# A change to a kernel

A Trainium2 kernel in Tile. Each change is traced through the code before it is run; then its result is given, and at the end why.

## The inputs

From the reference program:

~~~python
D_MODEL = 1024
BATCH = 1
SEQ = 512
DEPTH = 2
HEAD_DIM = 64
N_HEADS = D_MODEL // HEAD_DIM
D_FF = 4 * D_MODEL
DECAY_LORA = 64
AAA_LORA = 64
GATE_LORA = 160
N_SHIFT_MIX = 6
BLOCK_Q = 128
N_A_LAYERS = DEPTH // 2
N_B_LAYERS = DEPTH - N_A_LAYERS
NORM_EPS = 1e-6
GN_EPS = 64e-5
DEPTH_2 = 1
M_HEADS = 4
M_HEAD_DIM = 128
M_WIDTH = M_HEADS * M_HEAD_DIM
M_CHUNK = 128
CONV_WIDTH = 4
N_HEADS_2 = 8
N_KV_GROUPS = 2
N_REP = N_HEADS_2 // N_KV_GROUPS
N_HEAD_DIM = 64
N_WIDTH = N_HEADS_2 * N_HEAD_DIM
N_KV_WIDTH = N_KV_GROUPS * N_HEAD_DIM
CMP_BLOCK = 32
CMP_STRIDE = 16
CMP_HIDDEN = 2 * N_HEAD_DIM
SEL_BLOCK = 64
SEL_TOPK = 16
WINDOW = 512
NSA_Q_BLOCK = 64
REL_BUCKETS = 32
REL_MAX_DIST = 1024
N_BRANCH = 2
BRANCH_WIDTH = 512
D_FF_2 = -(-8 * D_MODEL // (3 * 256)) * 256
RMS_EPS = 1e-6
BIG = 1e9
IN_SIZES = (M_WIDTH, M_WIDTH, M_WIDTH, M_WIDTH, M_HEADS, M_HEADS,
            N_WIDTH, 6 * N_KV_WIDTH, 3 * N_HEADS_2, N_BRANCH * D_MODEL)
D_IN_TOTAL = sum(IN_SIZES)
def setup_inputs(seed=0):
    out = dict(first_inputs(seed))
    for name, value in second_inputs(seed + 1).items():
        if name != "x":
            out[name + "_2"] = value
    return out
def setup_inputs(seed=0):
    import zlib
    import numpy as np
    out = dict(_drawn_inputs(seed))
    spreads = {}
    factors = {'rwkv_w1': 8.0,
     'rwkv_w2': 8.0,
     'rwkv_a0': 4.129,
     'rwkv_a1': 4.284,
     'rwkv_a2': 4.305,
     'rwkv_k_k': 4.366,
     'rwkv_k_a': 3.219,
     'rwkv_lnx_w': 3.779,
     'rwkv_lnx_b': 8.0,
     'kv_norm_g': 4.382,
     'k_norm_g': 7.987,
     'attn_norm_g': 8.0,
     'q_norm_g': 8.0,
     'g_norm_mix_2': 7.857,
     'b_in_2': 3.533,
     'g_mlstm_head_2': 33.513,
     'pe_cmp_2': 5.161,
     'g_norm_ffn_2': 13.249,
     'g_final_2': 22.945}
    for name, (base, spread) in spreads.items():
        noise = np.random.default_rng([zlib.crc32(name.encode()), seed]).standard_normal(out[name].shape)
        drawn = base * np.exp(spread * noise) if base else spread * noise
        out[name] = __import__('jax').numpy.asarray(drawn.astype(out[name].dtype))
    for name, factor in factors.items():
        out[name] = (out[name] * factor).astype(out[name].dtype)
    return out
~~~

## The kernel

This version passes the check below. Parts that the changes do not touch are left out, as marked.

~~~python
from contextlib import ExitStack
import numpy as np
import concourse.bass as bass
import concourse.tile as tile
from concourse import mybir
F32 = mybir.dt.float32
F32R = mybir.dt.float32r
I32 = mybir.dt.int32
AF = mybir.ActivationFunctionType
OP = mybir.AluOpType
AX = mybir.AxisListType
PSUM = bass.MemoryType.PSUM
T, D, KT = 512, 1024, 8
NORM_EPS = 1e-6
GN_EPS = 64e-5
HALF = (slice(0, 64), slice(64, 128))
EXP_MHALF = 0.6065306597126334
CONST = {}
def _constants():
    p = np.arange(128)
    parts = {
# ... lines 22 to 32 left out
    at = 0
# ... lines 34 to 37 left out
PV = {}
# ... lines 39 to 50 left out
def _vectors(i):
    cols, at = [], 0
# ... lines 53 to 74 left out
    small = np.zeros((2, 128), np.float32)
# ... lines 76 to 94 left out
def _layout(i):
# ... lines 96 to 102 left out
    g1 = i["rwkv_g1"][0]
# ... lines 104 to 112 left out
    a["kvw"] = _rows(kv[:, :2 * D])
    a["wf"] = _cols(kv[:, 2 * D:], 16)[0]
# ... lines 115 to 118 left out
    kv2 = w[7].reshape(D, 6, 128)
# ... lines 120 to 122 left out
    a["w_kv"] = _cols(kv2[:, [0, 1, 2, 4]].reshape(D, 512))
    a["w_vv"] = _rows(kv2[:, [3, 5]].reshape(D, 256), 256)
    small = np.zeros((D, 96), np.float32)
    small[:, 0:4], small[:, 32:36], small[:, 64:88] = w[4], w[5], w[8]
    a["w_small"] = _cols(small, 96)[0]
# ... lines 128 to 142 left out
class Core:
    def __init__(self, tc, ins):
        self.tc, self.nc, self.ins = tc, tc.nc, ins
        self.st = ExitStack()
        self.lo_n = 0
    def pool(self, name, bufs=1, st=None, **k):
        return (st or self.st).enter_context(self.tc.tile_pool(name=name, bufs=bufs, **k))
    def setup(self):
        nc = self.nc
        self.const = self.pool("const")
        self.nrm = self.pool("nrm", 2)
        self.wst = self.pool("wst", 3)
        self.wsp = self.pool("wsp", 2)
        self.tmp = self.pool("tmp", 7)
        self.mm = self.pool("mm", 4, space=PSUM)
        self.xt = self.const.tile([128, KT, T], F32, name="xt")
        self.vec = self.const.tile(list(self.ins["vec"].shape), F32, name="vec")
        self.cst = self.const.tile(list(self.ins["cst"].shape), F32, name="cst")
    def c(self, name):
        at, n = CONST[name]
        return self.cst[:, at:at + n]
    def v(self, name, k):
        at, _ = PV[name]
# ... lines 166 to 176 stand in the diff
        n = cols // 2
        for eng, s in ((nc.vector, slice(0, n)), (nc.gpsimd, slice(n, cols))):
            eng.tensor_tensor(l[:, s], w[:, s], h[:, s].bitcast(F32), op=OP.subtract)
        return h, l
    def split(self, h, l, src, eng=None):
        nc = self.nc
        nc.scalar.activation(h, src, AF.Copy)
        (eng or nc.vector).tensor_tensor(l, src, h.bitcast(F32), op=OP.subtract)
    def mul3(self, out, a, b, first, last):
        mm = self.nc.tensor.matmul
        mm(out, lhsT=a[0], rhs=b[0], start=first, stop=False)
        mm(out, lhsT=a[0], rhs=b[1], start=False, stop=False)
        mm(out, lhsT=a[1], rhs=b[0], start=False, stop=last)
    def fm(self, w, xs, m=128, base=0):
        p = self.mm.tile([128, T], F32, name="p")
        n = len(xs)
        for k, x in enumerate(xs):
            s = slice(base + k * m, base + (k + 1) * m)
            self.mul3(p[:m], (w[0][:, s], w[1][:, s]), x, k == 0, k == n - 1)
        return p[:m]
    def fms(self, ws, xs, m=128):
        ps = [self.mm.tile([128, T], F32, name="p") for _ in ws]
        n = len(xs)
        for k, x in enumerate(xs):
            s = slice(k * m, (k + 1) * m)
            for p, w in zip(ps, ws):
                self.mul3(p[:m], (w[0][:, s], w[1][:, s]), x, k == 0, k == n - 1)
        return [p[:m] for p in ps]
    def rsqrt(self, y, x, w):
        nc = self.nc
        nc.vector.tensor_scalar(y.bitcast(I32), x.bitcast(I32), 1, None, op0=OP.logical_shift_right)
        nc.vector.tensor_scalar(y.bitcast(I32), y.bitcast(I32), -1.0, float(0x5F3759DF), op0=OP.mult, op1=OP.add)
        for _ in range(3):
# ... lines 210 to 240 stand in the diff
        return self.rms(pool, [self.xt[:, k] for k in range(KT)], col, row)
    def rwkv(self):
        nc, tc, ins = self.nc, self.tc, self.ins
        st = ExitStack()
        self.small = self.pool("small", 2, st=st)
        R = self.pool("rw", st=st)
        V = R.tile([128, KT, T], F32, name="V")
# ... lines 248 to 253 left out
        sr = ExitStack()
        R2 = self.pool("rw2", st=sr)
        AR = R2.tile([128, 8, 8, 2, 64], F32, name="AR")
        H = R2.tile([128, KT, T + 1], F32, name="H")
        sk = ExitStack()
        W0 = self.pool("rwa", st=sk)
        sx = ExitStack()
        X = self.pool("rx", st=sx, side="right")
        XH = X.tile([128, KT, T], F32R, name="XH")
        XL = X.tile([128, KT, T], F32R, name="XL")
        sy = ExitStack()
        Y = self.pool("ry", st=sy, side="right")
        reset = Y.tile([128, T], F32, name="reset")
        sub = reset
        ps = ExitStack()
        sm = self.pool("sm", 4, st=ps, space=PSUM)
        land = [AR[:, k].rearrange("p a b c -> p (a b c)")[:, :T] for k in range(KT)]
# ... lines 271 to 276 left out
        for e, p in enumerate((0, 3, 5)):
            nc.vector.tensor_scalar(om[:, e], mu[p], -1.0, 1.0, op0=OP.mult, op1=OP.add)
        at = PV["w0"][0]
        half = self.vec[:, at:at + 16]
        nc.vector.tensor_scalar(half, half, 0.5, None, op0=OP.mult)
        at = PV["k_a"][0]
        nc.vector.tensor_scalar(kas[:, :8], self.vec[:, at:at + 8], 0.5, None, op0=OP.mult)
        nc.vector.tensor_scalar(kas[:, 8:], self.vec[:, at:at + 8], -0.5, 1.0, op0=OP.mult, op1=OP.add)
        nc.vector.memset(H[:, :, 0:1], 0.0)
        rs = self.t("rs")
        self.ntag = "s"
        for _ in self.rms(sm, land, self.nrm.tile([128, 4], F32, name="col"), rs):
            pass
        xs = [(XH[:, k], XL[:, k]) for k in range(KT)]
        both = (nc.vector, nc.gpsimd)
        c64 = lambda x: x.rearrange("p (c t) -> p c t", t=64)
        def shift(k):
            nc.vector.scalar_tensor_tensor(H[:, k, 1:T + 1], land[k], self.v("rwkv_norm_g", k), rs,
                                           op0=OP.mult, op1=OP.mult)
        def mix(p, eng, ks=range(KT), low=None):
            less = mu[1] if p == 2 else om[:, p // 2]
            for k in ks:
                a = Y.tile([128, T], F32, name="mixa", bufs=3)
                nc.scalar.activation(a, H[:, k, 1:T + 1], AF.Copy, scale=less[:, k:k + 1])
                if eng is nc.vector:
                    eng.scalar_tensor_tensor(a, H[:, k, 0:T], self.v("mu", p * 8 + k), a, op0=OP.mult, op1=OP.add)
                    self.split(XH[:, k], XL[:, k], a, low or both[k % 2])
                else:
                    b = Y.tile([128, T], F32, name="mixa", bufs=3)
                    nc.scalar.activation(b, H[:, k, 0:T], AF.Copy, scale=self.v("mu", p * 8 + k))
                    eng.tensor_tensor(a, a, b, op=OP.add)
                    self.split(XH[:, k], XL[:, k], a, eng)
# ... lines 309 to 312 left out
        for e, p in enumerate((1, 4)):
# ... lines 314 to 325 left out
        wk = [self.chunk(ins["wk"][j]) for j in range(2)]
        outer_w = []
        for x, name in ((gh, "w2"), (gl, "a2")):
            w, x = self.wst.tile([128, 1024], F32, name="w"), x.rearrange("p a t -> p (a t)")
            nc.sync.dma_start(out=w, in_=ins[name].unsqueeze(0).to_broadcast([2, 64, 1024]))
            nc.scalar.activation(x, w, AF.Copy)
            nc.gpsimd.tensor_tensor(x[64:], w[64:], x[64:].bitcast(F32), op=OP.subtract)
            outer_w.append(x)
        inner = [sm.tile([128, T], F32, name="s") for _ in range(2)]
        for k in range(KT):
# ... lines 336 to 338 left out
            s = slice(128 * k, 128 * k + 128)
            for p, w in zip(inner, wa_parts):
                self.mul3(p, (w[0][:, s], w[1][:, s]), (h, l), k == 0, k == KT - 1)
        sk.close()
        sk = ExitStack()
        KB = self.pool("rk", st=sk).tile([128, 8, 8, 2, 64], F32, name="KB")
        mix(2, nc.vector, range(4), nc.vector)
        wa = self.t("wa")
# ... lines 347 to 362 stand in the diff
            x = wa[hs]
            if j == 0:
                nc.scalar.activation(x, x, AF.Tanh)
            h, l = self.t("th_h", dt=F32R), self.t("th_l", dt=F32R)[:64]
            nc.scalar.activation(h[:64], x, AF.Copy)
            nc.scalar.activation(h[64:], x, AF.Copy)
            nc.vector.tensor_tensor(l, x, h[hs].bitcast(F32), op=OP.subtract)
            def product(m):
                p = sm.tile([128, T], F32, name="s")
                s = slice(m * 128, m * 128 + 128)
                nc.tensor.matmul(p, lhsT=ws[:, s], rhs=h, start=True, stop=False)
                nc.tensor.matmul(p, lhsT=ws[:64, s], rhs=l, start=False, stop=True)
                return p
            return product
        def weigh(m):
            E, R, a, f = AR[:, m, :, 0, :], AR[:, m, :, 1, :], self.t("a"), self.t("f")
            K, B, L = KB[:, m, :, 0, :], KB[:, m, :, 1, :], self.t("L")
            nc.scalar.activation(L, w2(m), AF.Tanh, scale=0.5, bias=half[:, m:m + 1])
            nc.scalar.activation(a, a2(m), AF.Tanh, scale=0.5, bias=half[:, 8 + m:9 + m])
            nc.gpsimd.tensor_scalar(L, L, -0.5 * EXP_MHALF, -0.5 * EXP_MHALF, op0=OP.mult, op1=OP.add)
            nc.vector.tensor_tensor_scan(L, reset, L, 0.0, op0=OP.mult, op1=OP.add)
            nc.scalar.activation(B, c64(L), AF.Exp, scale=-1.0)
            nc.scalar.activation(R, c64(L), AF.Exp)
# ... lines 386 to 402 stand in the diff
        def rooted(m):
            x = self.t("nx")
            x, w = (x[:, 16 * i:16 * i + 16].rearrange("p (m i o) -> p m i o", i=4, o=2) for i in (0, 1))
            nc.vector.tensor_scalar(x, ss[:, m:m + 2], 1e-24, None, op0=OP.max)
            self.rsqrt(rn[:, m:m + 2], x, w)
        def normed(m):
            n = sm.tile([128, T], F32, name="s")
            for i in range(4):
                for o in range(2):
                    nc.tensor.matmul(n[o * 64:o * 64 + 64, i * 128:i * 128 + 128],
                                     lhsT=rn[:, m, i, o:o + 1].to_broadcast([128, 64]),
                                     rhs=self.c("ident"), start=True, stop=True)
            kk3, E, B = c64(V[:, m]), AR[:, m, :, 0, :], KB[:, m, :, 1, :]
# ... lines 416 to 421 stand in the diff
                    nc.tensor.matmul(q[o:o + 64, c], lhsT=B[o:o + 64, c], rhs=AR[o:o + 64, m, c, 0, :],
                                     start=True, stop=True)
            nc.vector.tensor_tensor(kk3, q, self.c("nstrict")[:, None, :].to_broadcast([128, 8, 64]), op=OP.mult)
        nc.gpsimd.memset(AR[:, :, :, 0, 0], 1.0)
        with tc.high_priority():
# ... lines 427 to 459 stand in the diff
        def flip(src, dst, b):
            q = sm.tile([128, 4, 128], F32, name="s")
            for j in range(4):
                nc.tensor.transpose(q[:64, j], src(4 * b + j), idn)
            for o in range(2):
                both_copy[(b + o) % 2](dst(slice(o * 64, o * 64 + 64), slice(4 * b, 4 * b + 4)),
# ... lines 466 to 471 stand in the diff
                           ap=[list(flat.ap[0]), [32 * 65, 2], [64, n], [1, m]])
        for s in range(1, 31):
            n = 31 - s
            w = sub[:, :2 * n * s].rearrange("p (x a b) -> p x a b", x=2, b=s)
            nc.vector.tensor_tensor(w, blocks(s + 1, n, s, 1).to_broadcast([128, 2, n, s]),
# ... lines 477 to 486 stand in the diff
            self.split(gh[:n, j], gl[:n, j], s, nc.gpsimd)
        nc.scalar.activation(gh[32:64, 1], gl[:32, 1].bitcast(F32), AF.Copy)
        nc.scalar.activation(gh[64:96, 1], gh[:32, 1].bitcast(F32), AF.Copy)
        mix(3, nc.gpsimd)
        V4 = V.rearrange("p k t -> p (k t)").rearrange("p (c m n) -> p c m n", m=8, n=64)
        def values(cb):
            def done(i, p):
                p4 = p.rearrange("p (m o n) -> p m o n", o=2, n=64)
                for e in range(2):
                    for o in range(2):
                        dst = V4[o * 64:o * 64 + 64, 2 * i + e, 4 * cb:4 * cb + 4]
                        src = p4[e * 64:e * 64 + 64, :, o]
                        if o == e:
                            nc.vector.tensor_copy(dst, src)
                        else:
                            nc.scalar.activation(dst, src, AF.Copy)
            return self.tm_steps(ins["wv"], cb, xs, done)
        for _ in values(0):
            pass
        sy.close()
        su = ExitStack()
# ... lines 508 to 510 left out
        def flips():
            for b in range(8):
                flip(lambda x: N[:, :, x], lambda o, x: U[o, :, x].rearrange("p i t -> p t i"), b)
                yield
            for b in range(16):
                flip(lambda t: N[:, t, :], lambda o, t: Ti[o, :, t].rearrange("p i t -> p t i"), b)
                yield
        def first(b):
            q = sm.tile([128, 16, 32], F32, name="s")
            g = self.t("g", [128, 16, 32])
            for j in range(16):
                i = b * 16 + j
                for o in (0, 64):
                    lo = slice(o + 32, o + 64)
                    nc.tensor.matmul(q[o:o + 32, j], lhsT=U[lo, i], rhs=Ti[lo, i, 32:], start=True, stop=True)
            for e, o in enumerate((0, 64)):
                both_copy[e](g[o:o + 32], q[o:o + 32])
            return g
        def second(b, g):
            r = sm.tile([128, 16, 32], F32, name="s")
            for j in range(16):
                i = b * 16 + j
                for o in (0, 64):
                    hi = slice(o, o + 32)
# ... lines 535 to 542 stand in the diff
                next(dense)
        g = []
        for n, b in enumerate((0, 1, -1, 2, -2, 3, -3)):
            for _ in range(2 if n < 5 else 3):
                next(dense, None)
            if b < 0:
# ... lines 549 to 551 left out
        for _ in dense:
            pass
        sx.close()
        sc = ExitStack()
        C1 = self.pool("rc", st=sc, side="right")
        C2 = self.pool("rc2", 2, st=sc, side="right")
# ... lines 558 to 561 left out
        G = self.xt
        ga = self.chunk(ins["g2"][0:128])
        gb = self.chunk(ins["g2"][128:160].unsqueeze(0).to_broadcast([3, 32, 1024]), rows=96)
        nc.scalar.activation(gb[0][64:96], gb[1][64:96].bitcast(F32), AF.Copy)
        at = PV["r_k"][0]
        rk = self.vec[:, at:at + 8, None]
        halves = [(m, slice(o, o + 64)) for m in range(8) for o in (0, 64)]
        b8 = lambda a: a[:, :, None].to_broadcast([128, 8, 64])
        st8 = [128, 8, 64]
        half_of = (slice(0, 64), slice(64, 128))
        new = lambda: sm.tile(st8, F32, name="s")
        stack = [128, 8, 2, 64]
        def left(c, XA):
            x = C2.tile(st8, F32, name="x", bufs=1)
            for j in range(2):
                q = self.mm.tile([128, 4, 128], F32, name="q", tag="p")
                for m, s in halves[8 * j:8 * j + 8]:
                    nc.tensor.matmul(q[s, m - 4 * j], lhsT=KB[s, m, c, 0],
                                     rhs=AR[s, m, c].rearrange("p a t -> p (a t)"), start=True, stop=True)
                ms = slice(4 * j, 4 * j + 4)
                mask = self.c("both")[:, None, :].to_broadcast([128, 4, 128])
                nc.vector.tensor_tensor(x[:, ms], q[:, :, :64], mask[:, :, :64], op=OP.mult)
                for o, s in enumerate(half_of):
                    nc.vector.tensor_tensor(XA[:64, ms, o], q[s, :, 64:], mask[s, :, 64:], op=OP.mult)
            return x
        def within(c, XA):
            q = self.mm.tile(st8, F32, name="q", tag="p")
            for m in range(8):
                for o, s in enumerate(half_of):
                    nc.tensor.matmul(q[half_of[1 - o], m], lhsT=KB[s, m, c, 1], rhs=AR[s, m, c, 1, :],
                                     start=True, stop=True)
            for o, s in enumerate(half_of[::-1]):
                nc.vector.tensor_tensor(XA[64:, :, o], q[s], self.c("incl")[s, None, :].to_broadcast([64, 8, 64]),
                                        op=OP.mult)
        def turned(c, BK):
            for j in range(2):
                q = self.mm.tile([128, 4, 128], F32, name="q", tag="p")
                for e in range(4):
                    nc.tensor.transpose(q[:, e], KB[:, 4 * j + e, c].rearrange("p a t -> p (a t)"), idn)
                both_copy[0](BK[:, 4 * j:4 * j + 4].rearrange("p m o n -> p m (o n)"), q)
        def gate(c):
            p = self.mm.tile([128, T], F32, name="p")
# ... lines 604 to 618 left out
        def norm(c, q, bo, out):
# ... lines 620 to 627 left out
            sq = self.t("gsq", st8)
# ... lines 629 to 652 left out
        def gated(m, eng, cs):
            z, ts = self.t("z"), slice(cs.start * 64, cs.stop * 64)
# ... lines 655 to 671 left out
        Sb = [self.pool(f"rs{j}", st=sc, side="right").tile(stack, F32, name="Sb") for j in range(2)]
# ... lines 673 to 735 left out
        def onto(m, p, w, ts, ks=range(KT)):
# ... lines 737 to 763 left out
    def mlp(self, j):
        nc, ins, G = self.nc, self.ins, 8
        st = ExitStack()
        M = self.pool("ml", st=st, side="right")
# ... lines 768 to 771 left out
        xs = self.scaled(XH, XL, f"mlp_norm_g{j}")
        self.ntag = "n"
        norm = self.residual(self.pool("nm", 2, st=st, space=PSUM), R2)
        w1, w2 = ins[f"mlp_in{j}"], ins[f"mlp_out{j}"]
        ng = w1.shape[0] // G
        hid = {}
# ... lines 778 to 789 left out
        def down(g):
            h = hid.pop(g)
            for m in range(8):
                p = self.fm(self.chunk(w2[g * 8 + m]), h)
                d = self.t("d")
                nc.vector.tensor_tensor(d, p, R2, op=OP.mult)
                nc.vector.tensor_tensor(self.xt[:, m], self.xt[:, m], d, op=OP.add)
# ... lines 797 to 811 left out
    def fm_steps(self, w, xs, done, base=0):
# ... lines 813 to 821 left out
    def begin(self, srcs, x, n):
        parts = []
        for src in srcs:
# ... lines 825 to 838 left out
    def tm_steps(self, w, cb, xs, done, n=512, between=None):
        ps = [self.mm.tile([128, n], F32, name="p", tag="p") for _ in range(4)]
        per = 1024 // n
        nch = KT // per
        for j in range(nch):
# ... lines 844 to 846 left out
            for i in range(4):
                ts = slice(i * 128, i * 128 + 128)
# ... lines 849 to 856 left out
        for _ in self.tm_steps(*args, **kw):
# ... lines 858 to 862 left out
        nc.scalar.activation(a, a, AF.Exp, scale=-1.0)
        nc.scalar.activation(a, a, AF.Ln, bias=self.c("ones")[:n, 0:1])
        nc.vector.scalar_tensor_tensor(f, f, 0.0, a, op0=OP.min, op1=OP.subtract)
    def fox(self):
        nc, tc, ins = self.nc, self.tc, self.ins
        st, sx, sf, ps = ExitStack(), ExitStack(), ExitStack(), ExitStack()
        self.small = self.pool("small", 2, st=st)
        X = self.pool("fxs", st=sx, side="right")
        F = self.pool("fx", st=sf)
# ... lines 872 to 879 left out
        V = F.tile([128, 4, D], F32, name="V")
        row = F.tile([128, T], F32, name="row")
        col = F.tile([128, 4], F32, name="col")
# ... lines 883 to 886 left out
        at = PV["q_norm_g"][0]
        nc.vector.tensor_scalar(gq, self.vec[:, at:at + 8], 0.125, None, op0=OP.mult)
        at = PV["k_norm_g"][0]
# ... lines 890 to 895 left out
        norm = self.residual(pT, row, col)
# ... lines 897 to 900 left out
        def heads(w, cb, j, gain, between):
            zs = [None] * 4
            ss = self.small.tile([128, 4, 8], F32, name="ss")
            def done(i, p):
                z = zs[i] = Z.tile([128, 8, 64], F32, name="z")
                nc.scalar.activation(z, p.rearrange("p (h n) -> p h n", n=64), AF.Copy, scale=col[:, i:i + 1])
                sq = self.t("sq", [128, 8, 64])
# ... lines 908 to 965 left out
        def attention(m):
# ... lines 967 to 988 left out
            for i in range(4):
                for a, hs in enumerate(HALF):
# ... lines 991 to 1001 left out
                    yield lambda i=i, a=a, z=z: turn(i, a, z)
# ... lines 1003 to 1014 left out
        xs = self.scaled(XH, XL, "attn_norm_g")
# ... lines 1016 to 1018 left out
        xs = self.scaled(XH, XL, "kv_norm_g")
# ... lines 1020 to 1022 left out
        for _ in range(20):
# ... lines 1024 to 1036 left out
        order = tc.manual_schedule(engines={mybir.EngineType.PE})
        order.__enter__()
        for _ in stack(0):
# ... lines 1040 to 1052 left out
    def weave(self, attention, dense, rates, lag=4):
# ... lines 1054 to 1069 left out
        for _ in dense:
            pass
    def soften(self, z, s, bias, weight=None):
        nc = self.nc
        mx = self.small.tile([128, 1], F32, name="mx", bufs=8)
        sm = self.small.tile([128, 1], F32, name="smx", bufs=8)
# ... lines 1076 to 1080 left out
        nc.vector.tensor_scalar(z, z, sm, None, op0=OP.mult)
# ... lines 1082 to 1089 left out
    def mixers(self):
        nc, tc, ins = self.nc, self.tc, self.ins
        st, sm, sl, ps = ExitStack(), ExitStack(), ExitStack(), ExitStack()
        self.small = self.pool("small", 2, st=st)
        M = self.pool("mx", st=st)
# ... lines 1095 to 1102 left out
        row = M.tile([128, T], F32, name="row")
        col = M.tile([128, 4], F32, name="col")
# ... lines 1105 to 1113 left out
        L = self.pool("lm", st=sm)
        L2 = self.pool("ml2", 2, st=sm)
        Z = self.pool("cmp", st=sl)
        idn, ones = self.c("ident"), self.c("ones")
# ... lines 1118 to 1122 left out
        xs = self.scaled(XH, XL, "g_norm_mix")
        norm = self.residual(pT, row, col)
        taps = L.tile([128, 32], F32, name="taps")
        qk = L.tile([128, 8, T], F32, name="qk")
        scale = 128 ** -0.5
# ... lines 1128 to 1147 left out
        at = PV["conv"][0]
# ... lines 1149 to 1152 left out
        at = PV["b_merge"][0]
        nc.vector.tensor_scalar(hm, self.vec[:, at:at + 16], 0.5, None, op0=OP.mult)
        at = PV["b_nq"][0]
# ... lines 1156 to 1202 left out
        rows = {}
        at = 0
        for n, w in (("mv", 512), ("mo", 512), ("vv", 256), ("gh", 512)):
            rows[n] = L.tile([128, w], F32, name="r" + n)
            src = ins["b_rows"]
# ... lines 1208 to 1271 left out
        def mlstm(h):
            q = pS.tile([128, T], F32, name="s")
            nc.tensor.matmul(q, lhsT=idn[:4, h:h + 1].to_broadcast([4, 128]), rhs=nn, start=True, stop=True)
            E = L2.tile([128, 4, 128], F32, name="E")
# ... lines 1276 to 1319 left out
            sq = self.t("hsq", [128, 4, 128])
# ... lines 1321 to 1335 left out
        dense = nsa_inputs()
        order = tc.manual_schedule(engines={mybir.EngineType.PE})
# ... lines 1338 to 1344 left out
        for _ in dense:
# ... lines 1346 to 1369 left out
        def stack(r, a):
            hs, other = HALF[a], HALF[1 - a]
# ... lines 1372 to 1378 left out
        def compressed(i):
            n = 8 * i + 7
            qs = [pS.tile([128, 4, 32], F32, name="s") for _ in range(2)]
            for h in range(8):
                hs = slice(h // 4 * 64, h // 4 * 64 + 64)
# ... lines 1384 to 1391 left out
            for g, q in enumerate(qs):
                hs = slice(4 * g, 4 * g + 4)
# ... lines 1394 to 1410 left out
        def attention(r):
# ... lines 1412 to 1433 left out
            for i in range(4):
                n = i * 128 + 128
                for b in range(2):
                    for g, hs in enumerate(HALF):
# ... lines 1438 to 1444 left out
                        yield lambda i=i, b=b, g=g, z=z: turn(i, b, g, z)
# ... lines 1446 to 1462 left out
        dense = merges()
        order = tc.manual_schedule(engines={mybir.EngineType.PE})
        order.__enter__()
        for _ in range(20):
# ... lines 1467 to 1474 left out
        for _ in range(4):
# ... lines 1476 to 1493 left out
        for m in range(2, 4):
            w = self.chunk(ins["w_branch"][4 + m])
            for e in range(2):
                p = self.fm(w, xs[4:], base=512 * e)
                if m == 3:
                    with tc.high_priority():
                        wo.append(self.chunk(ins["w_out"][e]))
                branch(2 * m + e, p)
        po = [self.mm.tile([128, T], F32, name="p") for _ in range(2)]
        for m, part in ((0, range(7)), (1, range(4)), (0, (7,)), (1, range(4, 8))):
            for k in part:
                self.mul3(po[m], (wo[m][0][:, ch8[k]], wo[m][1][:, ch8[k]]), xo[k], k == 0, k == 7)
            if 7 in part:
                nc.vector.tensor_tensor(self.xt[:, m], self.xt[:, m], po[m], op=OP.add)
        for m in range(2, 8):
            p = self.fm(self.chunk(ins["w_out"][m]), xo)
            nc.vector.tensor_tensor(self.xt[:, m], self.xt[:, m], p, op=OP.add)
        so.close()
        sg.close()
        ps.close()
        st.close()
    def compress(self, L, k, j, c2, kc, vc):
        nc, ins = self.nc, self.ins
        x = L.tile([128, 16, 2, 31], F32, name="fx", bufs=2)
        for e in range(2):
            for g, gs in enumerate(HALF):
                src = k[gs, 16 * e:16 * e + 496].rearrange("p (c l b) -> p b l c", l=8, b=2)
                for b, bs in enumerate(HALF):
                    dst = x[bs, 8 * e:8 * e + 8, g]
                    if b:
                        nc.vector.tensor_copy(dst, src[:, b])
                    else:
                        nc.scalar.activation(dst, src[:, b], AF.Copy)
        at = PV["pe"][0] + 16 * j
        x2 = x.rearrange("p a g c -> p a (g c)")
        nc.vector.tensor_tensor(x2, x2, self.vec[:, at:at + 16, None].to_broadcast([128, 16, 62]), op=OP.add)
        yield
        p = self.mm.tile([128, 2, 32], F32, name="p")
        for e in range(2):
# ... lines 1533 to 1537 left out
            if e == 0:
                yield
# ... lines 1540 to 1542 left out
        nc.scalar.activation(th[:, :, :31], p[:, :, :31], AF.Tanh, scale=0.5)
        nc.scalar.activation(hd[:, :, :31], p[:, :, :31], AF.Copy, scale=0.5)
        nc.vector.scalar_tensor_tensor(hd[:, :, :31], th[:, :, :31], 1.0, hd[:, :, :31], op0=OP.add, op1=OP.mult)
        yield
        if j == 0:
            q = self.mm.tile([128, 32], F32, name="p")
# ... lines 1549 to 1551 left out
        else:
            rp = L.tile([128, 2, 4, 32], F32, name="rp")
            nc.vector.tensor_copy(rp, hd[:, :, None, :].to_broadcast([128, 2, 4, 32]))
            yield
            for g in range(2):
                q = self.mm.tile([128, 64], F32, name="p")
# ... lines 1558 to 1576 stand in the diff
            hid[g] = [(hh[:, k], hl[:, k]) for k in range(n)]
            ahead = None
            for m in range(n):
                z = self.t("z")
                p = ahead or self.fm(self.chunk(ins["w_gate"][g * 8 + m]), xs)
                ahead = None
                next(norm, None)
                q = self.fm(self.chunk(ins["w_up"][g * 8 + m]), xs)
                next(norm, None)
                if g + m == 0:
                    ahead = self.fm(self.chunk(ins["w_gate"][1]), xs)
                    next(norm, None)
                nc.vector.tensor_tensor(z, p, row, op=OP.mult)
                nc.scalar.activation(z, z, AF.Silu)
                nc.vector.tensor_tensor(z, q, z, op=OP.mult)
                self.split(hh[:, m], hl[:, m], z)
        def down(g, n):
            h = hid.pop(g)
            for m in range(8):
                p = self.fm(self.chunk(ins[f"w_down{g}"][m], cols=n * 128), h)
                d = self.t("d")
                nc.vector.tensor_tensor(d, p, row, op=OP.mult)
                nc.vector.tensor_tensor(self.xt[:, m], self.xt[:, m], d, op=OP.add)
        up(0, 8)
        up(1, 8)
# ... lines 1602 to 1619 stand in the diff
    arrays = _layout(inputs)
    nc = bacc.Bacc("TRN2", target_bir_lowering=False, num_devices=1)
    ins = {n: nc.dram_tensor("in_" + n, a.shape, mybir.dt.from_np(a.dtype), kind="ExternalInput").ap()
           for n, a in arrays.items()}
    out = nc.dram_tensor("out", (KT, 128, T), F32, kind="ExternalOutput").ap()
    with tile.TileContext(nc) as tc:
        core = Core(tc, ins)
        with core.st:
            core.setup()
            core.rwkv()
            core.mlp(0)
# ... lines 1631 to 1637 stand in the diff
~~~

## The check

Each version is built for the chip and then run in the instruction-level simulator with its race detector on. The run must end, and the outputs must be finite and agree with the reference within bounds. A version can fail by a data race, a semaphore race, a deadlock, NaN or inf, wrong values, a read of memory that it has not written, or a refusal by the build. The simulator fills memory that was never written with NaN and refuses most reads of bytes that still belong to an earlier tile. Tile gives a tile its slot at its first write; tiles of one tag take their slots in the order in which the code first writes them, while other ready work may be reordered; a deadlock over slots is found when the kernel is built.

## Change 1, to the kernel above

~~~diff
--- before.py
+++ after.py
@@ -166,11 +166,10 @@
         return self.vec[:, at + k:at + k + 1]
     def t(self, name, shape=None, dt=F32):
         return self.tmp.tile(shape or [128, T], dt, name=name, tag="t")
-    def chunk(self, src, rows=128, cols=1024):
+    def chunk(self, src, rows=128, cols=1024, pool=None):
         nc = self.nc
         w = self.wst.tile([128, 1024], F32, name="w")
-        h = self.wsp.tile([128, 1024], F32R, name="wh")
-        l = self.wsp.tile([128, 1024], F32R, name="wl")
+        h, l = ((pool or self.wsp).tile([128, cols if pool else 1024], F32R, name=n) for n in ("wh", "wl"))
         w, h, l = (z[:rows, :cols] for z in (w, h, l))
         nc.sync.dma_start(out=w, in_=src)
         nc.scalar.activation(h, w, AF.Copy)
@@ -210,31 +209,39 @@
             nc.vector.tensor_tensor(w, y, y, op=OP.mult)
             nc.vector.scalar_tensor_tensor(w, w, -0.5, x, op0=OP.mult, op1=OP.mult)
             nc.vector.scalar_tensor_tensor(y, w, 1.5, y, op0=OP.add, op1=OP.mult)
-    def rms(self, pool, parts, col, row=None):
+    def rms(self, pool, parts, col, row=None, n=T, adds=None):
         nc = self.nc
-        acc = self.t("acc")
+        acc, last = self.t("acc")[:, :n], None
         for k, x in enumerate(parts):
             if k == 0:
                 nc.scalar.activation(acc, x, AF.Square)
             else:
-                s = self.t("sq")
+                s = self.t("sq")[:, :n]
                 nc.scalar.activation(s, x, AF.Square)
-                nc.vector.tensor_tensor(acc, acc, s, op=OP.add)
+                if adds and k == KT - 1:
+                    last = s
+                else:
+                    (adds or nc.vector).tensor_tensor(acc, acc, s, op=OP.add)
         yield
+        n //= 128
         p = pool.tile([128, T], F32, name="n", tag=self.ntag)
-        for i in range(4):
-            nc.tensor.matmul(p[:, 2 * i:2 * i + 2], lhsT=acc[:, i * 128:i * 128 + 128], rhs=self.c("ones")[:, :2],
-                             start=True, stop=True)
-        x, w = self.nrm.tile([128, 4], F32, name="nx"), self.nrm.tile([128, 4], F32, name="nw")
-        nc.vector.tensor_scalar(x, p[:, 0:8:2], 1.0 / D, NORM_EPS, op0=OP.mult, op1=OP.add)
+        at = [(i, x) for x in (acc, last) if x is not None for i in range(n)]
+        for e, (i, x) in enumerate(at):
+            nc.tensor.matmul(p[:, 2 * i:2 * i + 2], lhsT=x[:, i * 128:i * 128 + 128], rhs=self.c("ones")[:, :2],
+                             start=e == 0, stop=e == len(at) - 1)
+        x, w, col = self.nrm.tile([128, 4], F32, name="nx")[:, :n], self.nrm.tile([128, 4], F32, name="nw")[:, :n], col[:, :n]
+        nc.vector.tensor_scalar(x, p[:, 0:2 * n:2], 1.0 / D, NORM_EPS, op0=OP.mult, op1=OP.add)
         self.rsqrt(col, x, w)
         yield
         if row is not None:
             p = pool.tile([128, T], F32, name="n", tag=self.ntag)
-            for i in range(4):
+            for i in range(n):
                 nc.tensor.matmul(p[:, i * 128:i * 128 + 128], lhsT=col[:, i:i + 1].to_broadcast([128, 128]),
                                  rhs=self.c("ident"), start=True, stop=True)
-            nc.vector.tensor_copy(row, p)
+            if row is True:
+                yield p[:, :n * 128]
+            else:
+                nc.vector.tensor_copy(row, p)
     def residual(self, pool, row=None, col=None):
         if col is None:
             col = self.nrm.tile([128, 4], F32, name="col")
@@ -347,16 +354,19 @@
         with tc.high_priority():
             nc.scalar.activation(wa, inner[0], AF.Copy)
             nc.vector.tensor_tensor(wa[:, 1:], wa[:, 1:], inner[1][:, :T - 1], op=OP.add)
-        def four(name, b, ws=()):
-            ps = [self.mm.tile([128, T], F32, name="p") for _ in range(4)]
+        def banks(n=4):
+            return [self.mm.tile([128, T], F32, name="p") for _ in range(n)]
+        def four(name, b, ps, ws=()):
             for k in range(KT):
                 if k % 2 == 0:
                     w = ws[k // 2] if k // 2 < len(ws) else self.chunk(ins[name][4 * b + k // 2])
                 for m, p in enumerate(ps):
                     s = slice(k % 2 * 512 + m * 128, k % 2 * 512 + m * 128 + 128)
                     self.mul3(p, (w[0][:, s], w[1][:, s]), xs[k], k == 0, k == KT - 1)
-                yield
-            yield ps
+                    yield
+        def take(steps, n):
+            for _ in range(n):
+                next(steps, None)
         def outer(j):
             ws = outer_w[j]
             hs = slice(64 * j, 64 * j + 64)
@@ -386,17 +396,28 @@
             nc.scalar.activation(E[:, :, 1:], c64(L)[:, :, :63], AF.Exp)
             nc.gpsimd.tensor_scalar(f, a, kas[:, m:m + 1], kas[:, 8 + m:9 + m], op0=OP.mult, op1=OP.add)
             nc.gpsimd.tensor_copy(PC[:, m], R[:, :, 63])
-            nc.vector.tensor_tensor(c64(f), c64(f), B, op=OP.mult)
-            nc.vector.tensor_tensor(K, K, c64(f), op=OP.mult)
+            if m in known:
+                nc.vector.tensor_tensor(c64(f), c64(f), B, op=OP.mult)
+                nc.vector.tensor_tensor(K, K, c64(f), op=OP.mult)
+            else:
+                nc.vector.tensor_tensor(K, c64(f), B, op=OP.mult)
+                known.add(m)
             nc.gpsimd.tensor_scalar(a, a, 0.5, 0.5, op0=OP.mult, op1=OP.add)
             nc.gpsimd.tensor_tensor(B, c64(a), B, op=OP.mult)
         A3 = V.rearrange("p m (c t) -> p (m c) t", t=64)
+        known = set()
         def keyed(m, p):
+            with tc.high_priority():
+                nc.scalar.activation(V[:, m], p, AF.Copy, scale=self.v("k_k", m))
+                K = KB[:, m, :, 0, :]
+                if m in known:
+                    nc.vector.tensor_tensor(K, K, c64(p), op=OP.mult)
+                else:
+                    nc.vector.tensor_copy(K, c64(p))
+                    known.add(m)
+        def summed(m):
             sq = self.t("sq")
-            with tc.high_priority():
-                nc.scalar.activation(sq, p, AF.Square, scale=self.v("k_k", m))
-                nc.vector.tensor_copy(KB[:, m, :, 0, :], c64(p))
-                nc.scalar.activation(V[:, m], p, AF.Copy, scale=self.v("k_k", m))
+            nc.scalar.activation(sq, V[:, m], AF.Square)
             for i in range(4):
                 nc.tensor.matmul(ss[:, m, i], lhsT=sq[:, i * 128:i * 128 + 128],
                                  rhs=self.c("block")[:, 0:128:64], start=True, stop=True)
@@ -416,6 +437,8 @@
             nc.vector.tensor_tensor(V[:, m], V[:, m], n, op=OP.mult)
             nc.vector.tensor_tensor(E, E, kk3, op=OP.mult)
             nc.vector.tensor_tensor(B, B, kk3, op=OP.mult)
+        def tril(m):
+            kk3, B = c64(V[:, m]), KB[:, m, :, 1, :]
             q = sm.tile([128, 8, 64], F32, name="s")
             for c in range(8):
                 for o in (0, 64):
@@ -427,33 +450,56 @@
             w2, a2 = outer(0), outer(1)
         mix(2, nc.vector, range(4, 8), nc.vector)
         ss = sm.tile([128, 8, 4, 2], F32, name="s")
-        for ps4 in four("wk", 0, wk):
-            pass
+        def received(m, p):
+            r = AR[:, m, :, 1, :]
+            nc.vector.tensor_tensor(r, r, c64(p), op=OP.mult)
+        order = tc.manual_schedule(engines={mybir.EngineType.PE})
+        order.__enter__()
+        ps4 = banks()
+        dense = four("wk", 0, ps4, wk)
+        take(dense, 16)
+        for m in range(2):
+            weigh(m)
+            take(dense, 8)
+        weigh(2)
         for m, p in enumerate(ps4):
             keyed(m, p)
-        for k, ps4 in enumerate(four("wk", 1)):
-            if k in (0, 2, 4, 6):
-                weigh(k // 2)
+        ps4 = banks()
+        dense = four("wk", 1, ps4)
+        for m in range(4):
+            take(dense, 4)
+            summed(m)
+            if m in (1, 3):
+                weigh(3 + m // 2)
+        take(dense, 8)
+        weigh(5)
+        take(dense, 8)
         for m, p in enumerate(ps4):
             keyed(4 + m, p)
         mix(0, nc.vector, range(KT), nc.gpsimd)
-        for k, ps4 in enumerate(four("wr", 0)):
-            if k in (0, 2, 4, 6):
-                weigh(4 + k // 2)
-                rooted(k)
-        def received(m, p):
-            r = AR[:, m, :, 1, :]
-            nc.vector.tensor_tensor(r, r, c64(p), op=OP.mult)
+        ps4 = banks()
+        dense = four("wr", 0, ps4)
+        rooted(0)
+        rooted(2)
+        for m in range(4, 8):
+            take(dense, 4)
+            summed(m)
+            if m in (5, 7):
+                weigh(6 + m // 6)
+        rooted(4)
+        rooted(6)
+        take(dense, 16)
         for m, p in enumerate(ps4):
             received(m, p)
+        ps4 = banks()
+        dense = four("wr", 1, ps4)
         normed(0)
-        normed(1)
-        for k, ps4 in enumerate(four("wr", 1)):
-            if k < 3:
-                normed(2 * k + 2)
-                normed(2 * k + 3)
-        for m, p in enumerate(ps4):
-            received(4 + m, p)
+        take(dense, 2)
+        for m in range(8):
+            if m < 7:
+                normed(m + 1)
+                take(dense, 1)
+            tril(m)
         N = self.xt.rearrange("p a b -> p (a b)").rearrange("p (t s) -> p t s", s=64)
         idn = self.c("ident")
         both_copy = (lambda out, x: nc.scalar.activation(out, x, AF.Copy), nc.vector.tensor_copy)
@@ -466,6 +512,8 @@
                                        q[:64, :, o * 64:o * 64 + 64])
         for b in range(16):
             flip(lambda t: A3[:, :, t], lambda o, t: N[o, t, :], b)
+            if b % 2:
+                take(dense, 1)
         flat = self.xt.rearrange("p a b -> p (a b)")
         def blocks(t, n, c, m):
             return bass.AP(tensor=flat.tensor, offset=flat.offset + t * 64 + c,
@@ -477,10 +525,17 @@
                                     blocks(s, 1, 0, s).to_broadcast([128, 2, n, s]), op=OP.mult)
             nc.vector.tensor_tensor(blocks(s + 1, n, 0, s), blocks(s + 1, n, 0, s), w, op=OP.add)
         nc.gpsimd.memset(flat[:, 0:4096:65], 1.0)
-        mix(5, nc.vector)
-        for j, n in ((0, 128), (1, 32)):
-            g1 = self.chunk(ins["g1"][:, 1024 * j:1024 * j + 8 * n], cols=8 * n)
-            p = self.fm(g1, xs, n)
+        take(dense, 32)
+        for m, p in enumerate(ps4):
+            received(4 + m, p)
+        mix(5, nc.gpsimd)
+        g1 = [(n, self.chunk(ins["g1"][:, at:at + 8 * n], cols=8 * n), p[:n])
+              for (n, at), p in zip(((128, 0), (32, 1024)), banks(2))]
+        for k, x in enumerate(xs):
+            for n, w, p in g1:
+                s = slice(k * n, k * n + n)
+                self.mul3(p, (w[0][:, s], w[1][:, s]), x, k == 0, k == KT - 1)
+        for j, (n, w, p) in enumerate(g1):
             s = self.t("th")[:n]
             nc.scalar.activation(s, p, AF.Tanh, scale=0.5)
             nc.vector.tensor_scalar(s, s, 0.5, 0.5, op0=OP.mult, op1=OP.add)
@@ -535,8 +590,6 @@
                     nc.tensor.matmul(r[hi, j], lhsT=U[hi, i], rhs=g[hi, j], start=True, stop=True)
             for e, o in enumerate((0, 64)):
                 both_copy[e](Ti[o:o + 32, b * 16:b * 16 + 16, 32:], r[o:o + 32])
-        order = tc.manual_schedule(engines={mybir.EngineType.PE})
-        order.__enter__()
         dense = values(1)
         for n, _ in enumerate(flips()):
             if n < 8 or n % 2:
@@ -1558,19 +1611,21 @@
                 nc.tensor.matmul(q, lhsT=rp[:, g].rearrange("p r c -> p (r c)"), rhs=c2, start=True, stop=True)
                 nc.vector.tensor_tensor(vc[:, g], q[:, None, :].to_broadcast([128, 4, 64]),
                                         self.c("quarter")[:, :, None].to_broadcast([128, 4, 64]), op=OP.mult)
-    def ffn(self):
-        nc, ins = self.nc, self.ins
+    def ffn(self, out):
+        nc, tc, ins = self.nc, self.tc, self.ins
         st = ExitStack()
         self.small = self.pool("small", 2, st=st)
-        M = self.pool("ff", st=st, side="right")
+        sm = ExitStack()
+        M = self.pool("ff", st=sm, side="right")
+        row = self.pool("fr", st=st).tile([128, T], F32, name="row")
         Hd = self.pool("fh", 2, st=st)
         XH = M.tile([128, KT, T], F32R, name="XH")
         XL = M.tile([128, KT, T], F32R, name="XL")
-        row = M.tile([128, T], F32, name="row")
         xs = self.scaled(XH, XL, "g_norm_ffn")
         hid = {}
         self.ntag = "n"
-        norm = self.residual(self.pool("nm", 2, st=st, space=PSUM), row)
+        nm = self.pool("nm", 2, st=st, space=PSUM)
+        norm = self.residual(nm, row)
         def up(g, n):
             hh = Hd.tile([128, 8, T], F32R, name="hh")
             hl = Hd.tile([128, 8, T], F32R, name="hl")
@@ -1602,18 +1657,46 @@
         down(0, 8)
         up(2, 6)
         down(1, 8)
-        down(2, 6)
+        sm.close()
+        M = self.pool("fl", 8, st=st, side="right")
+        ws = [self.chunk(ins["w_down2"][m], cols=768, pool=M) for m in range(8)]
+        h = hid.pop(2)
+        n = T // 2
+        order = tc.manual_schedule(engines={mybir.EngineType.PE})
+        order.__enter__()
+        def half(ts, beside=iter(())):
+            hs = [(a[:, ts], b[:, ts]) for a, b in h]
+            for m in range(8):
+                p = self.mm.tile([128, T], F32, name="p")[:, :n]
+                for k, x in enumerate(hs):
+                    s = slice(k * 128, k * 128 + 128)
+                    self.mul3(p, (ws[m][0][:, s], ws[m][1][:, s]), x, k == 0, k == 5)
+                d, x = self.t("d")[:, :n], self.xt[:, m, ts]
+                nc.vector.tensor_tensor(d, p, row[:, ts], op=OP.mult)
+                nc.vector.tensor_tensor(x, x, d, op=OP.add)
+                if m in (1, 4, 5):
+                    next(beside, None)
+                yield x
+        def normed(ts, eng, *beside):
+            x = [self.xt[:, k, ts] for k in range(KT)]
+            for r in self.rms(nm, half(ts, *beside), self.nrm.tile([128, 4], F32, name="col"), True, n, eng):
+                yield
+            if eng is nc.gpsimd:
+                rs = self.small.tile([128, n], F32, name="rs")
+                nc.scalar.activation(rs, r, AF.Copy)
+                r = rs
+            for k in range(0, KT, 2):
+                y = M.tile([128, 2, n], F32, name="y")
+                for e in (0, 1):
+                    nc.scalar.activation(y[:, e], x[k + e], AF.Copy, scale=self.v("g_final", k + e))
+                    eng.tensor_tensor(y[:, e], y[:, e], r, op=OP.mult)
+                nc.sync.dma_start(out=out[k:k + 2, :, ts].rearrange("k p t -> p k t"), in_=y)
+        ahead = normed(slice(0, n), nc.gpsimd)
+        next(ahead)
+        for _ in normed(slice(n, T), nc.vector, ahead):
+            pass
+        order.__exit__(None, None, None)
         st.close()
-    def final(self, out):
-        nc = self.nc
-        self.small = self.pool("small", 2)
-        row = self.t("row")
-        for _ in self.residual(self.pool("nm", 2, space=PSUM), row):
-            pass
-        for k in range(KT):
-            y = self.t("y")
-            nc.vector.scalar_tensor_tensor(y, self.xt[:, k], self.v("g_final", k), row, op0=OP.mult, op1=OP.mult)
-            nc.sync.dma_start(out=out[k], in_=y)
 def kernel(**inputs):
     import concourse.bacc as bacc
     from concourse.bass_utils import run_bass_kernel_spmd
@@ -1631,7 +1714,6 @@
             core.fox()
             core.mlp(1)
             core.mixers()
-            core.ffn()
-            core.final(out)
+            core.ffn(out)
     r = run_bass_kernel_spmd(nc, [{"in_" + n: a for n, a in arrays.items()}], core_ids=[0])
     return np.ascontiguousarray(r.results[0]["out"].reshape(D, T).T)[None]
~~~

### Trace

1. Hunks in order.
- `chunk`: optional `pool`; tags `wh`/`wl`, width `cols` when a pool is given.
- `rms`: width `n`, add engine `adds`, separate `last`, one start flag per bank, `row is True` yields PSUM.
- `four`: takes its banks, yields 32 times; `banks` and `take` are new.
- `weigh`/`keyed`: order of the K product chosen by `known`; `summed` split out, `tril` split out of `normed`.
- Main order: PE manual schedule entered earlier; `wr` 1 spread over `normed`, `tril` and the flips; `mix(5)` moved to GpSimd; the `g1` chunks share one loop.
- Later `order` entry removed.
- `ffn(out)`: `row` in pool `fr`, `ff` closed early, pool `fl` with 8 buffers, last down product and final norm in halves; `final` removed.

2. `chunk`. The generator makes two tiles named "wh" and "wl". With no pool the shape is [128, 1024] from `wsp`, as before. With `cols=768` the subtract splits at 384, and h and l are full slices of [128, 768]. That closes by shape.

3. `rms` accumulation, `start=e == 0`. Ordinary call, n = 4: e = 0 writes columns 0:2 with start, and e = 1..3 write 2:4, 4:6, 6:8 without. Can those add onto stale data? The Trainium skill's PSUM page says `first_mm` clears the bits of the whole 2 KiB bank over the written quadrants, here all 128 partitions. So e = 1..3 find clear bits and overwrite. Half call, n = 2: e = 0, 1 carry `acc`, e = 2, 3 carry `last` onto the same columns with bits set, and add. The sum is the eight squares. `stop` falls only on the last matmul; the same page gives `last_mm` no effect, and the read waits for the PE writes. The read `p[:, 0:2 * n:2]` takes 4 or 2 columns, matching x.

4. Step counts of `four`. It yields once per (k, m), so 32. wk 0: 16 + 8 + 8 = 32 before `keyed`. wk 1: 4·4 + 8 + 8 = 32. wr 0: 4·4 + 16 = 32. wr 1: 2 + 7 + 8 flips = 17, and `take(dense, 32)` emits the other 15 before `received(4 + m, p)` and before `mix(5)` rewrites XH/XL. No bank is read while unfinished.

5. `known`. weigh(0), (1), (2) run first and write `K = f*B`; keyed(0..2) multiply by p. keyed(3) copies, and weigh(3) multiplies. weigh(4) comes at m = 3 (3 + 1), weigh(5) follows; keyed(4), (5) multiply, keyed(6), (7) copy. In wr 0, m = 5 gives 6 + 0 and m = 7 gives 6 + 1, so weigh(6) and weigh(7) find known entries. Each m gets k·f·B once, and K is written before each read. `known` is bound before the first call of `weigh`.

6. `summed` squares V after V took p·k_k: the same value as the removed scaled Square. Calls 0..3 follow keyed(0..3), calls 4..7 follow keyed(4..7). rooted(0) and rooted(2) read ss entries 0..3 after summed(3); rooted(4) and rooted(6) come after summed(7). `normed` changes V only after that. Each ss matmul has start and stop on its own columns; a start clears bits, not neighbouring data.

7. Slots of tag "t", 7. `outer` keeps h and l twice, 4 slots, until weigh(7). `weigh` adds L, a, f: 7 in all. Does `wa` make an eighth? Its last reader is inside `outer`, before the first `weigh`. `sq` and `nx` follow after L, a, f of earlier weighs have all their readers emitted. Can the fixed PE order wait in a circle? The matmul in `summed` needs sq, which needs a slot from a `weigh` whose products stand earlier on PE. Each wait points backward.

8. PSUM slots. mm has 4: each new `banks()` writes after `keyed` or `received` emitted the readers of the old four, and those readers need no later PE work. sm has 4: ss holds one through rooted(6), w2 and a2 take two. During `normed(m + 1)` and `tril(m)` n and q take two. A full set of earlier products drains through ACT.

9. `tril`. It reads B and AR index 0 after `normed(m)` multiplied both by kk3, then overwrites V[:, m]; the flips read `A3` after tril(7). Delaying `received(4..7)` touches only AR index 1; `PC` was copied from R in `weigh`, earlier. The scratch `sub = reset` is written after the last scan in weigh(7).

10. `mix(5, nc.gpsimd)` takes the branch where ACT makes a and b and GpSimd adds SBUF operands; no PSUM operand. `om[:, 2]` is set for p = 5. `g1`: two chunks fit `wsp`'s 2 slots; widths 1024 and 256 at columns 0 and 1024 equal the old ones. The two groups lie in separate banks. gh and gl, which held the LoRA weights, are overwritten after weigh(7) read them.

11. `ffn` space. `ff` closes after up(2, 6), the last reader of XH/XL; `fl` opens on the same right side. It holds 2·8·3 = 48 KiB of weights and 8·2 = 16 KiB of y. With `fh` 64, `fr` 2 and rs 2 that is 132 KiB over the shared pools. The rwkv phase holds V 16, AR 32, H 16, KB 32, XH/XL 32 and reset plus mixa 8, thus 136 KiB over the same pools before gh and gl. The new total is below one that already builds.

12. Half generators. `next(ahead)` runs all eight m of columns 0:256 and stops at the first yield. In the second half, m = 1 emits the sums and rsqrt, m = 4 the row, m = 5 ends `rms` with r = p and writes the outputs. acc, last of the first half and acc, d of the second make 4 of 7 "t" slots before the reader is emitted. With d and sq in the first half the count stays low too; acc already outlived seven later squares in the old `rms`, so slots are not tied to strict rotation. Tag "n" has 2 slots and at most two live tiles in order. Does GpSimd read r in PSUM? `nc.scalar.activation(rs, r, AF.Copy)` moves it to SBUF first; the vector half reads r beside SBUF y, a single PSUM input.

13. Output. Four y per half, 8 slots, DMA [128, 2, 256] to two feature blocks, `ts` covering 0:256 and 256:512. All 512 columns of 8 blocks are written once. xt of the first half is complete before its squares, since `yield x` follows the add.

14. Removed `order` entry: the earlier entry covers that region. The rwkv exit stands in lines left out.

15. Weighing. No fault follows from the printed lines. The riskiest new access is the non-starting matmul in `rms` onto columns 2:8, closed by the whole-bank clear of `start=e == 0`; second is the tight seven "t" slots under fixed PE order. The forecast is that the version passes, with residual doubt over left-out lines and slot scheduling.

Verdict before the run: it passes the check (chance of passing: 82 in 100).

### Result

The version passed the check.

## Why change 1 passed

A near version read memory that it had not written, or went out of bounds:

~~~text
RuntimeError: Attempt to read data for sbuf tensor KB_313 (id: 65) accessed memory that's potentially conflicting with
  - by_179 (line 312, 
~~~

From that version to this one (the hunks that bear on the fault; 5 others are left out):

~~~diff
--- before.py
+++ after.py
@@ -390,13 +397,23 @@
             nc.gpsimd.tensor_scalar(f, a, kas[:, m:m + 1], kas[:, 8 + m:9 + m], op0=OP.mult, op1=OP.add)
             nc.gpsimd.tensor_copy(PC[:, m], R[:, :, 63])
-            nc.vector.tensor_tensor(c64(f), c64(f), B, op=OP.mult)
-            nc.vector.tensor_tensor(K, K, c64(f), op=OP.mult)
+            if m in known:
+                nc.vector.tensor_tensor(c64(f), c64(f), B, op=OP.mult)
+                nc.vector.tensor_tensor(K, K, c64(f), op=OP.mult)
+            else:
+                nc.vector.tensor_tensor(K, c64(f), B, op=OP.mult)
+                known.add(m)
             nc.gpsimd.tensor_scalar(a, a, 0.5, 0.5, op0=OP.mult, op1=OP.add)
             nc.gpsimd.tensor_tensor(B, c64(a), B, op=OP.mult)
         A3 = V.rearrange("p m (c t) -> p (m c) t", t=64)
+        known = set()
         def keyed(m, p):
             with tc.high_priority():
                 nc.scalar.activation(V[:, m], p, AF.Copy, scale=self.v("k_k", m))
-                nc.vector.tensor_copy(KB[:, m, :, 0, :], c64(p))
+                K = KB[:, m, :, 0, :]
+                if m in known:
+                    nc.vector.tensor_tensor(K, K, c64(p), op=OP.mult)
+                else:
+                    nc.vector.tensor_copy(K, c64(p))
+                    known.add(m)
         def summed(m):
             sq = self.t("sq")
~~~

The fault lies in the first read of `K = KB[:, m, :, 0, :]`. The new order calls `weigh(0)`, `weigh(1)` and `weigh(2)` between and just after the `take(dense, ...)` calls of `wk` 0, before any `keyed`. `KB` is opened just after `sk.close()` ends an earlier pool, so its bytes are not its own until written. The near version kept `nc.vector.tensor_tensor(K, K, c64(f), op=OP.mult)` unconditionally in `weigh`, with `nc.vector.tensor_copy(KB[:, m, :, 0, :], c64(p))` in `keyed`. Under that order the first touch of index 0 for m = 0 is therefore a read; the near version's own calls are not printed, but the message fits this.

The message names a read of `KB_313` that conflicts with `by_179`, likely an earlier owner of those bytes; the part printed does not name the reading line.

In this version `if m in known` fails on the first visit, so `weigh` writes `nc.vector.tensor_tensor(K, c64(f), B, op=OP.mult)`, and the later `keyed` multiplies by p. For m = 3, 6 and 7 `keyed` comes first and copies. The kernel before the change was safe because `keyed(m, p)` always preceded `weigh(m)`.

The deciding rule comes from the check: most reads of bytes that still belong to an earlier tile are refused, and the read of `K` by `nc.vector.tensor_tensor` was one of them. The near code would also have had `keyed` overwrite the f·B factor (not run).

On a chip. No chip run of this version is shown, and a pass in the simulator leaves that open.

The trace in hindsight. Step 5 decided it: it followed `known` through all eight m and found K written before each read, with k, f and B each entering once. The recounts hold: 32 yields per `four`, 17 plus 15 for `wr` 1, seven "t" slots during `weigh`, 132 KiB against 136 KiB. Step 15 ranked the `rms` matmuls and the "t" slots as riskiest, while the near run broke at the place step 5 had closed. Step 14 rested on left-out lines for the exit of `order`. The pass settles, for the build and simulator, the doubts on slots under the fixed PE order and on space.

To carry over. When a change moves one of two steps that together fill a buffer ahead of the other, check for every index which step touches it first, and that this first touch writes and the second combines instead of overwriting.
